# A change to a kernel

A Trainium2 kernel in raw Bass. Each change is traced through the code before it is run; then its result is given, and at the end why.

## The inputs

From the reference program:

~~~python
D_MODEL = 1024
BATCH = 1
SEQ = 256
DEPTH = 1
MEM_LEN = 256
EPS = 1e-6
CHUNK = 64
SSD_D_INNER = D_MODEL
SSD_HEAD_DIM = 64
SSD_HEADS = SSD_D_INNER // SSD_HEAD_DIM
SSD_GROUPS = 2
SSD_STATE = 128
SSD_CONV = 4
SSD_CONV_CH = SSD_D_INNER + 2 * SSD_GROUPS * SSD_STATE
DT_MIN = 1e-3
DT_MAX = 1e-1
GLA_HEADS = 4
GLA_DK = D_MODEL // 2
GLA_DV = D_MODEL
GLA_HEAD_K = GLA_DK // GLA_HEADS
GLA_HEAD_V = GLA_DV // GLA_HEADS
GLA_GATE_RANK = 16
GLA_TAU = 16.0
XATTN_HEADS = 4
XATTN_HEAD_DIM = D_MODEL // XATTN_HEADS
D_FF = -((-8 * D_MODEL) // (3 * 256)) * 256
IN_SIZES = (SSD_D_INNER, SSD_CONV_CH, SSD_HEADS,
            GLA_DK, GLA_DK, GLA_DV, GLA_DV, GLA_GATE_RANK,
            D_MODEL, D_MODEL)
IN_WIDTH = sum(IN_SIZES)
DEPTH_2 = 2
N_META = 16
N_MIXERS = 2
SB_HEADS = 16
SB_HEAD_DIM = D_MODEL // SB_HEADS
Q_BLOCK = 128
LRU_WIDTH = D_MODEL
LRU_BLOCKS = 8
LRU_BLOCK_DIM = LRU_WIDTH // LRU_BLOCKS
CONV_WIDTH = 4
LRU_C = 8.0
D_FF_2 = 4 * D_MODEL
def setup_inputs(seed=0):
    out = dict(first_inputs(seed))
    for name, value in second_inputs(seed + 1).items():
        if name != "x":
            out[name + "_2"] = value
    return out
def setup_inputs(seed=0):
    import zlib
    import numpy as np
    out = dict(_drawn_inputs(seed))
    spreads = {}
    factors = {'ssd_conv_b': 3.063,
     'ssd_norm': 4.524,
     'gla_b_a': 8.0,
     'gla_norm': 7.939,
     'norm_xattn': 8.0,
     'norm_mem': 8.0,
     'norm_ffn': 3.404,
     'norm_mix_2': 3.08,
     'lru_conv_b_2': 23.107,
     'lru_b_rg_2': 114.941,
     'lru_b_ig_2': 29.187,
     'norm_final_2': 23.511,
     'norm_mlp_2': 4.298}
    for name, (base, spread) in spreads.items():
        noise = np.random.default_rng([zlib.crc32(name.encode()), seed]).standard_normal(out[name].shape)
        drawn = base * np.exp(spread * noise) if base else spread * noise
        out[name] = __import__('jax').numpy.asarray(drawn.astype(out[name].dtype))
    for name, factor in factors.items():
        out[name] = (out[name] * factor).astype(out[name].dtype)
    return out
~~~

## The kernel

This version passes the check below. Parts that the changes do not touch are left out, as marked.

~~~python
from contextlib import ExitStack
import concourse.bass as bass
from concourse import mybir
P = 128
F32 = mybir.dt.float32
F32R = mybir.dt.float32r
BF16 = mybir.dt.bfloat16
U32 = mybir.dt.uint32
SIGN = 1 << 31
ALU = mybir.AluOpType
ACT = mybir.ActivationFunctionType
AX = mybir.AxisListType.X
D = 1024
KB = D // P
T1 = 256
META = 16
T2 = T1 + META
EPS = 1e-6
CHUNK = 64
NCH = T1 // CHUNK
SSD_HEADS = 16
GLA_HEADS = 4
XH = 4
SBH = 16
FFN_KB = 22
MLP_KB = 32
RING = 4
BIG = 1e30
KPAD = 3 * P
PAIRS = SBH // 2
ZC = 768
QC = ZC // 2
PHASES = [
    ("xbc", 12, 12), ("q", 4, 4), ("k", 4, 4), ("v", 8, 8), ("z", 8, 8), ("r", 8, 8), ("gs", 8, 8),
    ("gg", 8, 8), ("ups", 8, 8), ("upg", 8, 8), ("wo", 8, 8), ("xk", 8, 8), ("xq", 8, 8), ("xv", 8, 8),
    ("xo", 8, 8), ("ffi", 44, 44), ("ffo", 22, 8), ("sq", 8, 8), ("sk", 8, 8), ("sv", 8, 8),
    ("so", 8, 8), ("up0", 32, 32), ("dn0", 32, 8), ("rec", 8, 8), ("gate", 8, 8),
    ("lo", 8, 8), ("up1", 32, 32), ("dn1", 32, 8), ("rgig", 2, 16),
]
TURNS = []
for _phase in PHASES:
    if _phase[0] == "gate":
        TURNS.append(("gate", 8, 24))
    elif _phase[0] == "sq":
        TURNS.append(("sqk", 16, 16))
    elif _phase[0] not in ("sk", "rgig"):
        TURNS.append(_phase)
UNITS = {}
OUTS = {}
_u = _e = 0
for _name, _n, _o in TURNS:
    UNITS[_name], OUTS[_name] = (_u, _n), _e
    _u += _n
    _e += _o
NU = _u
WOVEN = UNITS["sqk"][0]
REC_OUT = [OUTS["rec"] + n for n in (0, 1, 2, 3, 4, 5, 6, 15)]
GATE_OUT = [OUTS["rec"] + n for n in (16, 17, 26, 27, 28, 29, 30, 31)]
RG_OUT = [OUTS["rec"] + n for n in (7, 9, 11, 13, 18, 20, 22, 24)]
def source(u):
    if WOVEN <= u < WOVEN + 16:
        return WOVEN + 8 * ((u - WOVEN) % 2) + (u - WOVEN) // 2
    return u
MISC = ["st_mix", "gate0", "gate1", "ctok", "cb0", "cb1", "xt0", "xt1", "xt2", "xt3",
        "kht0", "kht1", "att0", "att1", "u0", "u1", "u2", "u3", "u4", "u5", "o0", "o1", "st_ssd", "o2", "o3",
        "st_gla0", "st_gla1", "st_mem", "st_xattn", "pt0", "pt1", "pt2", "pt3",
        "st_ffn", "st_sb", "st_fin1", "st_mlp0", "st_lru", "st_mlp1", "st_fin2"]
R = {name: n for n, name in enumerate(MISC)}
GROUPS = [(("gate0", "gate1"), (3, 0)),
          (("cb0", "cb1", "xt0", "xt1", "xt2", "xt3"), (3, 0, 1, 2, 3, 2))]
BANK = {name: 3 for name in MISC}
FREE = dict(R)
for _names, _banks in GROUPS:
    for _i, _name in enumerate(_names):
        BANK[_name] = _banks[_i]
        FREE[_name] = max([R[_names[0]]] + [R[_names[_j]] + 1 for _j in range(_i) if _banks[_j] == _banks[_i]])
BANK["st_fin1"], FREE["st_fin1"] = 2, R["st_sb"]
OPER = {name: n for n, name in enumerate(["mix", "xattn", "ffn", "sb", "mlp0", "lru", "mlp1"])}
STAT = {name: n for n, name in enumerate(["mix", "xattn", "ffn", "fin1", "mlp0", "lru", "mlp1", "fin2"])}
SUMS = {name: {"mix": 4, "fin2": KB - 2}.get(name, KB - 1) for name in STAT}
SUM0 = {name: sum(SUMS[x] for x in list(STAT)[:n]) for name, n in STAT.items()}
PARAMS = [("mix", 8), ("mem", 8), ("xattn", 8), ("ffn", 8), ("fin1", 8), ("sb", 8), ("mlp0", 8),
          ("lru", 8), ("mlp1", 8), ("fin2", 8), ("convw", 48), ("convb", 12), ("dskip", 8),
          ("ssdn", 8), ("glan", 2), ("glab", 4), ("dtb", 1), ("alog", 1), ("lconvw", 32),
          ("lconvb", 8), ("brg", 8), ("big", 8), ("lam", 8)]
PC = {}
_c = 0
for _name, _n in PARAMS:
    PC[_name] = _c
    _c += _n
NPAR = _c
CONV_AT = [c + c // 2 + 1 for c in range(12)]
SILU_AT = [11 + 2 * c // 3 for c in range(12)]
def blk(t, b, lo, hi):
    if isinstance(b, int):
        return t[:, b, lo:hi]
    return t[:, bass.ds(b, 1), lo:hi].rearrange("p o n -> p (o n)")
def col(t, c):
    if isinstance(c, int):
        return t[:, c:c + 1]
    return t[:, bass.ds(c, 1)]
def blocks_kernel(nc, w, wsmall, wa2, par, xT, memT, metaT, out):
    with ExitStack() as ctx:
        def sb(name, shape, dt=F32, stack=ctx):
            return stack.enter_context(nc.sbuf_tensor(name, shape, dt))
        def sem(name):
            return ctx.enter_context(nc.semaphore(name))
        raw = sb("raw", [P, RING, 1024])
        whi = sb("whi", [P, RING, KB, P], F32R)
        wlo = sb("wlo", [P, RING, KB, P], F32R)
        hT = sb("hT", [P, KB, T2])
        xh = sb("xh", [P, KB, T2], F32R)
        xl = sb("xl", [P, KB, T2], F32R)
        yh = sb("yh", [P, KB, T2], F32R)
        yl = sb("yl", [P, KB, T2], F32R)
        sq = sb("sq", [P, KB, T2])
        pr = sb("pr", [P, NPAR])
        ident = sb("ident", [P, P])
        mean1024 = sb("mean1024", [P, P])
        mean512 = sb("mean512", [P, P])
        mean256 = sb("mean256", [P, P])
        minus = sb("minus", [P, P])
        tri = sb("tri", [P, P])
        ntri = sb("ntri", [P, P], F32R)
        nones = sb("nones", [P, P], F32R)
        cmask2 = sb("cmask2", [P, 2, P], BF16)
        cmask16 = sb("cmask16", [P, SBH, META], BF16)
        identb = sb("identb", [P, P], BF16)
        bigm = sb("bigm", [P, P], BF16)
        rt = sb("rt", [P, T2])
        rstd = sb("rstd", [P, T2])
        rstdh = sb("rstdh", [P, T2])
        rtt = sb("rtt", [P, 3])
        rtok = sb("rtok", [P, 3])
        t4 = sb("t4", [P, 4, T2])
        small = sb("small", [P, 96])
        halfc = small[:, 0:60]
        expa = small[0:16, 60:61]
        dec = small[:, 64:80].rearrange("p (h c) -> p h c", h=4)
        s1 = ExitStack()
        convin = sb("convin", [P, 12, 3 + T1], stack=s1)
        xc = sb("xc", [P, 12, T1], stack=s1)
        qf = sb("qf", [P, 4, T1], stack=s1)
        kf = sb("kf", [P, 4, T1], stack=s1)
        kt = sb("kt", [P, 4, T1], stack=s1)
        bcn = sb("bcn", [P, 4, T1], stack=s1)
        etmp = sb("etmp", [P, 4, T1], stack=s1)
        khk = sb("khk", [P, 2, 512], stack=s1)
        vt = sb("vt", [P, 2, D], stack=s1)
        sz = sb("sz", [P, KB, T1], stack=s1)
        sr = sb("sr", [P, KB, T1], stack=s1)
        sg1 = sb("sg1", [P, KB, T1], stack=s1)
        sg2 = sz
        xk_ = sb("xdt", [P, 2, D], stack=s1)
        csn = sb("csn", [16, 384], stack=s1)
        cs2 = sb("cs2", [P, 384], F32R, stack=s1)
        sel2 = sb("sel2", [P, SSD_HEADS], F32R, stack=s1)
        ctok = sb("ctok", [P, 4, 16], stack=s1)
        wsh = sb("wsh", [P, KB, 48], F32R, stack=s1)
        wsl = sb("wsl", [P, KB, 48], F32R, stack=s1)
        flat = xk_[:, :, :].rearrange("p a b -> p (a b)")
        smt, xdt, adt, one16, lnb = [flat[:, 256 * n:256 * n + 256] for n in range(5)]
        wsr = flat[:, 1280:1664]
        dtT = flat[:, 1664:1920]
        wa = bcn[:, :, :].rearrange("p a b -> p (a b)")[:, 0:512]
        cflat = convin[:, :, :].rearrange("p a b -> p (a b)")
        y = cflat[:, 0:2048].rearrange("p (b t) -> p b t", b=KB)
        att = cflat[:, 2048:3072].rearrange("p (t h l) -> p t h l", t=2, h=4)
        state = (kf, bcn, etmp)
        o = flat.rearrange("p (b t) -> p b t", b=KB)
        sflat = sq[:, :, :].rearrange("p a b -> p (a b)")
        CB = sflat[:, 0:768].rearrange("p (g l) -> p g l", g=2)
        L = sflat[:, 768:1920].rearrange("p (n l) -> p n l", n=3)
        ry = kt[:, 0:2, :]
        ro = khk[:, :, :].rearrange("p a b -> p (a b)").rearrange("p (h t) -> p h t", h=4)
        s1.close()
        s2 = ExitStack()
        mem = sb("mem", [P, KB, T1], stack=s2)
        memsq = sb("memsq", [P, KB, T1], stack=s2)
        memh = sb("memh", [P, KB, T1], F32R, stack=s2)
        meml = sb("meml", [P, KB, T1], F32R, stack=s2)
        xkT = sb("xkT", [P, KB, T1], stack=s2)
        xqT = sb("xqT", [P, KB, T1], stack=s2)
        xv = sb("xv", [P, 2, D], stack=s2)
        prob = sb("prob", [P, 2, 2, T1], stack=s2)
        probT = sb("probT", [P, XH, 2, T1], stack=s2)
        mx = sb("mx", [P, XH, 2], stack=s2)
        sums = sb("sums", [P, XH, 2], stack=s2)
        rsum = sb("rsum", [P, XH, 2], stack=s2)
        rstdm = sb("rstdm", [P, T1], stack=s2)
        s2.close()
        s3 = ExitStack()
        hh = sb("hh", [P, MLP_KB, T2], F32R, stack=s3)
        hl = sb("hl", [P, MLP_KB, T2], F32R, stack=s3)
        sqb = sb("sqb", [P, KB, T2], stack=s3)
        both = sb("both", [P, KB], stack=s3)
        mtok = sb("mtok", [P, KB, META], stack=s3)
        s3.close()
        s4 = ExitStack()
        rtf = sb("rtf", [P, T1], stack=s4)
        sqT = sb("sqT", [P, KB, T2], stack=s4)
        skT = sb("skT", [P, KB, KPAD], stack=s4)
        sv = sb("sv", [P, 3, D], stack=s4)
        svT = sb("svT", [P, 2, KPAD], stack=s4)
        sp = sb("sp", [P, ZC], stack=s4)
        softp = sb("softp", [P, 2, ZC], stack=s4)
        softh = sb("softh", [P, 2, ZC], F32R, stack=s4)
        softl = sb("softl", [P, 2, ZC], F32R, stack=s4)
        wT = sb("wT", [P, PAIRS + 1, ZC], stack=s4)
        zq = wT[:, PAIRS, :].rearrange("r (g k) -> r g k", g=2)
        rdiag = sq[:, 0, 0:2 * P].rearrange("p (t c) -> p t c", t=2)
        sqt = t4[:, 0, 0:256].rearrange("p (n q) -> p n q", n=PAIRS)
        tvt = [t4[:, 1, 0:256], t4[0:64, 2, 0:P]]
        s4.close()
        s5 = ExitStack()
        recin = sb("recin", [P, KB, 3 + T2], stack=s5)
        uu = sb("uu", [P, KB, T2], stack=s5)
        thr = sb("thr", [P, KB, T2], stack=s5)
        thi = sb("thi", [P, KB, T2], stack=s5)
        aa = sb("aa", [P, KB, T2], stack=s5)
        gg = sb("gg", [P, KB, T2], stack=s5)
        sb("below", [P, 4480], stack=s5)
        half = sb("half", [P, 32], stack=s5)
        rgw = sb("rgw", [P, 2, D], stack=s5)
        s5.close()
        acc = ctx.enter_context(nc.psum_tensor("acc", [P, 4, 512], F32))
        mix = ctx.enter_context(nc.psum_tensor("mix", [P, 4, 512], F32))
        zflat = mix[:, :, :].rearrange("p b c -> p (b c)")
        ztail = zflat[:, 0:ZC]
        zpair = [mix[:, 2 * n:2 * n + 2, 0:QC] for n in range(2)]
        turned = [acc[:, 0, 288:480], mix[:, 1, 128:192]]
        tails = [(0, 6, turned[0].rearrange("p (a q) -> p a q", q=2 * META)),
                 (6, 8, turned[1].rearrange("p (a q) -> p a q", q=2 * META))]
        tailv = [mix[:, 0, 0:256], mix[0:64, 1, 0:P]]
        def packed(tile):
            n = tile.shape[1] * T1
            return tile[:, :, :].rearrange("p a b -> p (a b)")[:, 0:n].rearrange("p (a b) -> p a b", b=T1)
        xh1, xl1, yh1, yl1, hh1, hl1 = [packed(tile) for tile in (xh, xl, yh, yl, hh, hl)]
        def operands(T):
            return (xh1, xl1) if T == T1 else (xh, xl)
        def hidden(T):
            return (hh1, hl1) if T == T1 else (hh, hl)
        MISCB = 3
        xbank = (2, 0, 1, 2)
        landed = [sem(f"landed{j}") for j in range(RING)]
        hi_ready, lo_ready, unit_done = sem("hi_ready"), sem("lo_ready"), sem("unit_done")
        evacuated = [sem(f"evacuated{j}") for j in range(4)]
        misc_ready, misc_free = sem("misc_ready"), sem("misc_free")
        head_ready, head_free = sem("head_ready"), sem("head_free")
        y_ready, y_free = sem("y_ready"), sem("y_free")
        consts = sem("consts")
        par_in, x_in, x2_in, meta_in, ws_in, wa_in, mem_in = [sem(n) for n in
            ("par_in", "x_in", "x2_in", "meta_in", "ws_in", "wa_in", "mem_in")]
        xh_ready, xl_ready, sq_ready = sem("xh_ready"), sem("xl_ready"), sem("sq_ready")
        rstd_ready, rstdh_ready = sem("rstd_ready"), sem("rstdh_ready")
        sum_ready, msum_ready = sem("sum_ready"), sem("msum_ready")
        ws_ready, wsl_ready = sem("ws_ready"), sem("wsl_ready")
        small_done, small_read = sem("small_done"), sem("small_read")
        th_ready, silu_done = sem("th_ready"), sem("silu_done")
        conv_step, conv_th, conv_out = sem("conv_step"), sem("conv_th"), sem("conv_out")
        conv_first = sem("conv_first")
        dt_step, dt_act = sem("dt_step"), sem("dt_act")
        sums_hi, sums_lo = sem("sums_hi"), sem("sums_lo")
        gla_step, gla_act = sem("gla_step"), sem("gla_act")
        M_ready, att_sel = sem("M_ready"), sem("att_sel")
        n_sq, n_r, n_y, o_step = sem("n_sq"), sem("n_r"), sem("n_y"), sem("o_step")
        n_sums = sem("n_sums")
        yh_ready, yl_ready, merged = sem("yh_ready"), sem("yl_ready"), sem("merged")
        memh_ready, meml_ready, memsq_ready = sem("memh_ready"), sem("meml_ready"), sem("memsq_ready")
        sm_step, pv_done = sem("sm_step"), sem("pv_done")
        hid_ready, hh_ready, hl_ready = sem("hid_ready"), sem("hh_ready"), sem("hl_ready")
        sbconsts, sbzero, sb_abs, sb_act, soft_ready, softh_ready, softl_ready, tri_ready, wT_ready = [sem(n) for n in
            ("sbconsts", "sbzero", "sb_abs", "sb_act", "soft_ready", "softh_ready", "softl_ready", "tri_ready",
             "wT_ready")]
        tail_done = sem("tail_done")
        svT_ready, svt_done = sem("svT_ready"), sem("svt_done")
        tv_done, tv_ready = sem("tv_done"), sem("tv_ready")
        sqt_ready, tq_done, tq_ready = sem("sqt_ready"), sem("tq_done"), sem("tq_ready")
        both_ready, meta_ready, metah_ready, metal_ready, metasq_ready, sqb_ready, sumb_ready = [sem(n) for n in
            ("both_ready", "meta_ready", "metah_ready", "metal_ready", "metasq_ready", "sqb_ready", "sumb_ready")]
        fin_step, out_done = sem("fin_step"), sem("out_done")
        scaled_h, diag_ready, spread_done = sem("scaled_h"), sem("diag_ready"), sem("spread_done")
        lru_step, lru_done, rg_in, lru_zero, lam_step = [sem(n) for n in
            ("lru_step", "lru_done", "rg_in", "lru_zero", "lam_step")]
        tap_done, conv_done, loga_ready, drive_step, scan_done, tanh_done, decay_done, root_done = [sem(n) for n in
            ("tap_done", "conv_done", "loga_ready", "drive_step", "scan_done", "tanh_done", "decay_done", "root_done")]
        def g(name, b=0):
            return col(pr, PC[name] + b)
        block = ctx.enter_context(nc.Block())
        @block.sync
        def _(sp_):
            sp_.dma_start(raw[:, 0, :], w[0, :, :]).then_inc(landed[0], 16)
            sp_.dma_start(hT[:, 0:4, META:T2], xT[:, 0:4, :]).then_inc(x_in, 16)
            sp_.dma_start(hT[:, 4:8, META:T2], xT[:, 4:8, :]).then_inc(x2_in, 16)
            sp_.dma_start(raw[:, 1, :], w[1, :, :]).then_inc(landed[1], 16)
            sp_.dma_start(wsr, wsmall).then_inc(ws_in, 16)
            for j in range(2, RING):
                sp_.dma_start(raw[:, j, :], w[j, :, :]).then_inc(landed[j], 16)
            def straight(first, stop):
                with sp_.Fori(first, stop) as i:
                    for j in range(RING):
                        sp_.wait_ge(lo_ready, 4 * i + (j - 3))
                        sp_.dma_start(raw[:, j, :], w[bass.ds(4 * i + j, 1), :, :].rearrange("o p n -> (o p) n"))\
                           .then_inc(landed[j], 16)
            def reordered(first, stop):
                for u in range(first * RING, stop * RING):
                    sp_.wait_ge(lo_ready, u - 3)
                    sp_.dma_start(raw[:, u % RING, :], w[source(u), :, :]).then_inc(landed[u % RING], 16)
            straight(1, WOVEN // RING)
            reordered(WOVEN // RING, (WOVEN + 15) // RING + 1)
            straight((WOVEN + 15) // RING + 1, NU // RING)
            for u in range(NU // RING * RING, NU):
                sp_.wait_ge(lo_ready, u - 3)
                sp_.dma_start(raw[:, u % RING, :], w[u, :, :]).then_inc(landed[u % RING], 16)
            for b in range(0, KB, 2):
                sp_.wait_ge(fin_step, KB + b // 2 + 1)
                sp_.dma_start(out[:, b, :], hT[:, b, META:T2]).then_inc(out_done, 16)
            sp_.wait_ge(out_done, 16 * KB)
        @block.gpsimd
        def _(pool):
            for tile, value in ((ident, 0.0), (mean1024, 1.0 / D), (mean512, 1.0 / 512), (mean256, 1.0 / 256),
                                (identb, 0.0), (bigm, 0.0)):
                pool.memset(tile[:, :], value).then_inc(consts, 1)
            pool.memset(convin[:, :, 0:3], 0.0).then_inc(consts, 1)
            pool.memset(kt[:, :, :], 1.0).then_inc(consts, 1)
            pool.memset(one16[0:16, :], 1.0).then_inc(consts, 1)
            pool.memset(khk[:, 0, 0:384], 0.0).then_inc(consts, 1)
            pool.wait_ge(consts, 10)
            pool.tensor_copy(cs2[:, :], khk[:, 0, 0:384]).then_inc(consts, 1)
            ktc = kt[:, :, :].rearrange("p a (c s) -> p (a c) s", s=CHUNK)
            pool.memset(ktc[:, :, 0:1], 0.0).then_inc(consts, 1)
            for tile in (ident, identb):
                pool.affine_select(out=tile[:, :], in_=tile[:, :], compare_op=ALU.not_equal, fill=1.0, base=0,
                                   pattern=[[-1, P]], channel_multiplier=1).then_inc(consts, 1)
            pool.affine_select(out=bigm[:, :], in_=bigm[:, :], compare_op=ALU.is_ge, fill=BIG, base=0,
                               pattern=[[1, P]], channel_multiplier=-1).then_inc(consts, 1)
            for tile, value in ((minus[:, :], -1.0), (tri[:, :], -1.0), (cmask2[:, :, :], 0.0), (cmask16[:, :, :], 0.0)):
                pool.memset(tile, value).then_inc(sbconsts, 1)
            pool.wait_ge(sbconsts, 4)
            pool.affine_select(out=tri[:, :], in_=tri[:, :], compare_op=ALU.is_ge, fill=0.0, base=0,
                               pattern=[[-1, P]], channel_multiplier=1).then_inc(sbconsts, 1)
            for tile, n, q in ((cmask2, 2, P), (cmask16, SBH, META)):
                pool.affine_select(out=tile[:, :, :], in_=tile[:, :, :], compare_op=ALU.is_gt, fill=-BIG, base=0,
                                   pattern=[[0, n], [1, q]], channel_multiplier=-1).then_inc(sbconsts, 1)
            pool.wait_ge(sbconsts, 7)
            for tile, exact in ((tri, ntri), (minus, nones)):
                pool.tensor_copy(exact[:, :], tile[:, :]).then_inc(sbconsts, 1)
            def masked_decay(h):
                if h == 0:
                    pool.wait_ge(misc_free, R["cb1"] + 1)
                pool.wait_ge(head_free, h + 1)
                pool.tensor_tensor(L[:, h % 3, :], L[:, h % 3, :], CB[:, h // 8, :], ALU.mult).then_inc(M_ready, 1)
            for h in range(10):
                masked_decay(h)
            for t in range(2):
                pool.wait_ge(misc_free, R[f"att{t}"] + 1)
                a = att[:, t, :, :]
                pool.affine_select(out=a, in_=a, compare_op=ALU.is_ge, fill=0.0, base=0,
                                   pattern=[[0, 4], [1, P]], channel_multiplier=-1).then_inc(att_sel, 1)
                pool.wait_ge(att_sel, 2 * t + 1)
                pool.affine_select(out=a[:, :, CHUNK:P], in_=a[:, :, CHUNK:P], compare_op=ALU.is_ge, fill=0.0,
                                   base=-CHUNK, pattern=[[0, 4], [0, CHUNK]], channel_multiplier=1)\
                    .then_inc(att_sel, 1)
                for h in ((10, 11), (12, 13, 14, 15))[t]:
                    masked_decay(h)
            for b in range(KB):
                pool.wait_ge(yh_ready, b + 1)
                pool.tensor_tensor(yl1[:, b, 0:T1], y[:, b, :], yh1[:, b, 0:T1].bitcast(F32), ALU.subtract)\
                    .then_inc(yl_ready, 1)
            pool.wait_ge(unit_done, UNITS["sqk"][0])
            pool.memset(sqt, 0.0).then_inc(sbzero, 1)
            pool.memset(svT[:, :, T2:KPAD], 0.0).then_inc(sbzero, 1)
            pool.memset(zq[:, :, T2:KPAD], 0.0).then_inc(sbzero, 1)
            pool.wait_ge(unit_done, UNITS["rec"][0])
            pool.memset(recin[:, :, 0:3], 0.0).then_inc(lru_zero, 1)
        @block.tensor
        def _(pe):
            def products(dst, slot, n, rh, rl, first, last):
                nc.tensor.matmul(dst, whi[:, slot, n, :], rh, start=first, stop=False)
                nc.tensor.matmul(dst, whi[:, slot, n, :], rl, start=False, stop=False)
                return nc.tensor.matmul(dst, wlo[:, slot, n, :], rh, start=False, stop=last)
            def high_products(dst, slot, n, rh, rl, first):
                nc.tensor.matmul(dst, whi[:, slot, n, :], rh, start=first, stop=False)
                nc.tensor.matmul(dst, whi[:, slot, n, :], rl, start=False, stop=False)
            def low_products(dst, slot, blocks, rh, last):
                for k in blocks:
                    ins = nc.tensor.matmul(dst, wlo[:, slot, k, :], rh(k), start=False, stop=last and k == KB - 1)
                return ins
            def unit(phase, m, j, ah, al, T, turn=None, ready=None):
                u0, e0 = UNITS[phase][0], OUTS[phase]
                if ready is None:
                    pe.wait_ge(hi_ready, m + (u0 + 1))
                else:
                    pe.wait_ge(lo_ready, m + (u0 + 1))
                if turn is None:
                    if (e0 + m) // 4:
                        pe.wait_ge(evacuated[j], (e0 + m) // 4)
                else:
                    pe.wait_ge(evacuated[j], turn + e0 // 4)
                if ready is not None:
                    for k in range(KB):
                        pe.wait_ge(ready[0], ready[1] + k + 1)
                        last = products(acc[:, j, 0:T], (u0 + j) % 4, k, ah[:, k, 0:T], al[:, k, 0:T],
                                        k == 0, k == KB - 1)
                    last.then_inc(unit_done, 1)
                    return
                for k in range(KB):
                    high_products(acc[:, j, 0:T], (u0 + j) % 4, k, ah[:, k, 0:T], al[:, k, 0:T], k == 0)
                pe.wait_ge(lo_ready, m + (u0 + 1))
                low_products(acc[:, j, 0:T], (u0 + j) % 4, range(KB), lambda k: ah[:, k, 0:T], True)\
                    .then_inc(unit_done, 1)
            def project(phase, ah, al, T, ready=None, statistics=None):
                first = 0
                if statistics is not None:
                    first = 1
                    for j in range(4):
                        unit(phase, j, j, ah, al, T, ready=ready if j == 0 else None)
                        if j == 0:
                            statistics()
                with pe.Fori(first, UNITS[phase][1] // 4) as i:
                    for j in range(4):
                        unit(phase, 4 * i + j, j, ah, al, T, turn=i, ready=ready if j == 0 else None)
# ... lines 423 to 439 left out
            def misc_bank(name):
                if FREE[name]:
                    pe.wait_ge(misc_free, FREE[name])
                return mix[:, BANK[name], :]
# ... lines 444 to 453 left out
            def stream_stats(stat, T, tiles=()):
                pe.wait_ge(sum_ready, SUM0[stat] + SUMS[stat])
                mean_squares("st_" + stat, [sq[:, KB - 1, :]], T, tiles)
# ... lines 457 to 469 left out
            def operand(norm):
                return xl_ready, KB * OPER[norm]
# ... lines 472 to 491 left out
            def dt_by_token():
                dst = misc_bank("ctok")
                pe.wait_ge(dt_step, 5)
                for n, src in enumerate((csn[:, 0:P], csn[:, P:2 * P], dtT[0:16, 0:P], dtT[0:16, P:2 * P])):
                    last = nc.tensor.transpose(dst[:, 16 * n:16 * n + 16], src, ident[0:16, 0:16])
                last.then_inc(misc_ready, 1)
            def cb(grp):
                dst = misc_bank(f"cb{grp}")
                pe.wait_ge(conv_out, 12)
                nc.tensor.matmul(dst[:, 0:256], xc[:, 8 + grp, 0:P], xc[:, 10 + grp, :], start=True, stop=True)
                nc.tensor.matmul(dst[:, 256:384], xc[:, 8 + grp, P:2 * P], xc[:, 10 + grp, P:2 * P],
                                 start=True, stop=True).then_inc(misc_ready, 1)
            def x_by_token(n):
                t, hf = divmod(n, 2)
                dst = misc_bank(f"xt{n}")
                for i in range(4):
                    last = nc.tensor.transpose(dst[:, P * i:P * i + P], xc[:, 4 * hf + i, P * t:P * t + P], ident[:, :])
                last.then_inc(misc_ready, 1)
# ... lines 510 to 535 left out
            def kh_by_token(t):
                dst = misc_bank(f"kht{t}")
                pe.wait_ge(gla_step, 6)
                for h in range(GLA_HEADS):
                    last = nc.tensor.transpose(dst[:, P * h:P * h + P], etmp[:, h, P * t:P * t + P], ident[:, :])
                last.then_inc(misc_ready, 1)
            def gla_scores(t):
                dst = misc_bank(f"att{t}")
                for h in range(GLA_HEADS):
                    last = nc.tensor.matmul(dst[:, P * h:P * h + P], kt[:, h, P * t:P * t + P],
                                            qf[:, h, P * t:P * t + P], start=True, stop=True)
                last.then_inc(misc_ready, 1)
# ... lines 548 to 643 left out
            def mem_stats():
                pe.wait_ge(msum_ready, KB - 1)
                mean_squares("st_mem", [memsq[:, KB - 1, :]], T1, tiles1)
# ... lines 647 to 705 left out
            HB = SSD_HEADS + XH
# ... lines 707 to 735 left out
            def tail_scores():
                pe.wait_ge(wT_ready, PAIRS - 1)
                pe.wait_ge(sqt_ready, 2)
                for p in range(PAIRS):
                    at = 32 * (p % 4)
                    last = nc.tensor.matmul(mix[at:at + 32, p // 4, 0:T2], sqt[:, p, :], skT[:, p, 0:T2],
                                            start=True, stop=True, skip_group_check=True)
                last.then_inc(tq_done, 1)
# ... lines 744 to 799 left out
            def tail_turn(part):
                pe.wait_ge(tv_ready, part + 1)
                if part == 0:
                    nc.tensor.transpose(turned[0][:, 0:P], tvt[0][:, 0:P], ident[:, :])
                    last = nc.tensor.transpose(turned[0][:, P:192], tvt[0][0:64, P:256], ident[0:64, 0:64])
                else:
                    last = nc.tensor.transpose(turned[1], tvt[1], ident[0:64, 0:64])
                last.then_inc(tail_done, 1)
            def value_unit(n):
                unit("sv", n, n % 4, xh, xl, T2)
            def values_by_token(n):
                pe.wait_ge(svT_ready, n + 1)
                for t in range(3):
                    last = nc.tensor.transpose(acc[:, n % 4, P * t:P * t + P], svT[:, n % 2, P * t:P * t + P], ident[:, :])
                last.then_inc(svt_done, 1)
# ... lines 815 to 847 left out
            def so_part(m, first, stop):
                pe.wait_ge(lo_ready, u0 + m + 1)
                pe.wait_ge(evacuated[m], OUTS["so"] // 4)
                pe.wait_ge(yl_ready, 40 if first else 37)
                for k in range(first, stop):
                    last = products(acc[:, m, 0:T2], (u0 + m) % 4, k, yh[:, k, :], yl[:, k, :], k == 0, k == KB - 1)
                if first:
                    last.then_inc(unit_done, 1)
# ... lines 856 to 868 left out
            def mlp(n, T):
                project(f"up{n}", *operands(T), T, operand(f"mlp{n}"),
                        statistics=lambda: stream_stats(f"mlp{n}", T))
                with pe.Fori(0, 2) as i:
                    for m in range(4):
                        deep4(f"dn{n}", m, i, T)
            def deep4(phase, m, i, T):
                u0, e0 = UNITS[phase][0], OUTS[phase]
                hid0 = FFN_KB + MLP_KB * (phase == "dn1")
                pe.wait_ge(evacuated[m], i + e0 // 4)
                for k in range(MLP_KB):
                    if k % 8 == 0:
                        pe.wait_ge(lo_ready, 16 * i + (u0 + 4 * m + k // 8 + 1))
                    if m == 0:
                        pe.wait_ge(hl_ready, hid0 + k + 1)
                    last = products(acc[:, m, 0:T], (u0 + k // 8) % 4, k % 8, hidden(T)[0][:, k, 0:T], hidden(T)[1][:, k, 0:T],
                                    k == 0, k == MLP_KB - 1)
                    if k % 8 == 7:
                        last.then_inc(unit_done, 1)
# ... lines 888 to 904 left out
            def rec_unit(m, ready=None):
                lru_unit(UNITS["rec"][0] + m, REC_OUT[m], 0, ready)
            def gate_unit(m):
                lru_unit(UNITS["gate"][0] + m, GATE_OUT[m], META)
            def lru_gates(b):
                pe.wait_ge(conv_done, b + 1)
                for i in range(2):
                    n = RG_OUT[b] + i
                    pe.wait_ge(evacuated[n % 4], n // 4)
                    nc.tensor.matmul(acc[:, n % 4, 0:T2], rgw[:, i, P * b:P * b + P], uu[:, b, :], start=True, stop=True)\
                        .then_inc(lru_done, 1)
# ... lines 916 to 950 left out
        def halves(x):
            return x.rearrange("k (h q) -> k h q", h=2)
        @block.scalar
        def _(act):
            def split_hi(base, units=0):
                j = base % 4
                act.wait_ge(landed[j], units * 4 + 16 * (base // 4 + 1))
                if base >= RING:
                    act.wait_ge(unit_done, units + (base - 3))
                act.activation(whi[:, j, :, :].rearrange("p k c -> p (k c)"), raw[:, j, :], ACT.Copy)\
                    .then_inc(hi_ready, 1)
            def square(b, T):
                act.activation(blk(sq, b, 0, T), blk(hT, b, T2 - T, T2), ACT.Square).then_inc(sq_ready, 1)
            def operand(norm, b, T):
                act.activation(blk(operands(T)[0], b, 0, T), blk(hT, b, T2 - T, T2), ACT.Copy,
                               scale=col(pr, b + PC[norm])).then_inc(xh_ready, 1)
                square(b, T)
# ... lines 968 to 976 left out
            def load_tables(tables):
                act.add_instruction(mybir.InstLoadActFuncSet(act_func_set_id=tables, name=nc.get_next_instruction_name(),
                                                             engine=mybir.EngineType.Activation))
            def units_loop(phase, body=None):
                u0, n = UNITS[phase]
                with act.Fori(0, n // 4) as i:
                    for j in range(4):
                        split_hi(u0 + j + 4, 4 * i)
                        if body is not None:
                            body(i, j)
# ... lines 987 to 1007 left out
            def softplus_abs(x, dst, done):
                act.activation(dst, x, ACT.Abs).then_inc(done, 1)
            def softplus_exp(dst, done, n):
                act.wait_ge(done, n + 1)
                act.activation(dst, dst, ACT.Exp, scale=-1.0).then_inc(done, 1)
            def softplus_log(dst, done, n):
                act.wait_ge(done, n + 2)
                act.activation(dst, dst, ACT.Ln, bias=1.0).then_inc(done, 1)
            def softplus_of(x, dst, done, n):
                softplus_abs(x, dst, done)
                softplus_exp(dst, done, n)
                softplus_log(dst, done, n)
# ... lines 1020 to 1137 left out
            def merge(i, j):
                act.wait_ge(merged, 4 * i + (j + 1))
                act.activation(blk(yh1, 4 * i + j, 0, T1), blk(sg1, 4 * i + j, 0, T1), ACT.Copy, scale=0.5)\
                    .then_inc(yh_ready, 1)
            units_loop("upg", merge)
            act.wait_ge(mem_in, 16)
            def after_wo(i, j):
                b = 4 * i + j
                act.activation(blk(memh, b, 0, T1), blk(mem, b, 0, T1), ACT.Copy, scale=col(pr, b + PC["mem"]))\
                    .then_inc(memh_ready, 1)
                act.activation(blk(memsq, b, 0, T1), blk(mem, b, 0, T1), ACT.Square).then_inc(memsq_ready, 1)
# ... lines 1149 to 1158 left out
            def values_hi(h):
                act.wait_ge(y_ready, 8 + h + 1)
                for vb in range(2):
                    act.activation(yh1[:, 2 * h + vb, 0:T1], mix[:, xbank[h], 256 * vb:256 * vb + 256], ACT.Copy)\
                        .then_inc(yh_ready, 1)
# ... lines 1164 to 1192 left out
            def swiglu(i, j):
                if j % 2 == 0:
                    act.wait_ge(evacuated[j], i + (OUTS["ffi"] // 4 + 1))
                    act.activation(t4[:, j + 1, 0:T1], t4[:, j, 0:T1], ACT.Tanh).then_inc(th_ready, 1)
                else:
                    act.wait_ge(hid_ready, 4 * i + (j + 1))
                    act.activation(blk(hh1, 2 * i + j // 2, 0, T1), t4[:, j, 0:T1], ACT.Copy).then_inc(hh_ready, 1)
# ... lines 1200 to 1224 left out
            HB = SSD_HEADS + XH
            load_tables(6)
            def soft_terms(p):
                act.wait_ge(sb_abs, p + 1)
                act.activation(sp[:, :], sp[:, :], ACT.Exp).then_inc(sb_act, 1)
                act.wait_ge(sb_act, 2 * p + 1)
                act.activation(sp[:, :], sp[:, :], ACT.Ln, bias=1.0).then_inc(sb_act, 1)
            def soft_hi(p):
                act.wait_ge(soft_ready, p + 1)
                if p >= 2:
                    act.wait_ge(tri_ready, p - 1)
                act.activation(softh[:, p % 2, :], softp[:, p % 2, :], ACT.Copy).then_inc(softh_ready, 1)
            def weights(p):
                act.wait_ge(tri_ready, p + 1)
                if p < PAIRS:
                    act.activation(halves(wT[:, p, :]), zpair[p % 2], ACT.Exp).then_inc(wT_ready, 1)
                else:
                    act.activation(wT[:, p, :], ztail, ACT.Exp).then_inc(wT_ready, 1)
            def sqk_hi(n):
                split_hi(UNITS["sqk"][0] + n + 4)
            def sv_hi(n):
                split_hi(UNITS["sv"][0] + n + 4)
            def values_out(n):
                act.wait_ge(svt_done, n + 1)
                act.activation(sv[:, :, P * n:P * n + P], acc[:, n % 4, 0:3 * P].rearrange("p (t c) -> p t c", t=3),
                               ACT.Copy).then_inc(evacuated[n % 4], 1)
# ... lines 1251 to 1270 left out
            def pairs_out(n):
                act.wait_ge(pv_done, 2 * n + 2)
                act.activation(yh[:, 2 * n:2 * n + 2, 0:T1], mix[:, 3 - n, :].rearrange("p (a q) -> p a q", a=2),
                               ACT.Copy).then_inc(yh_ready, 1)
            def tails_out(part):
                first, stop, src = tails[part]
                act.wait_ge(tail_done, part + 1)
                for h in range(2):
                    o_ = slice(64 * h, 64 * h + 64)
                    act.activation(yh[o_, first:stop, T1:T2], src[o_, :, META * h:META * h + META], ACT.Copy)\
                        .then_inc(yh_ready, 1)
            def tail_copy(part):
                act.wait_ge(tv_done, part + 1)
                act.activation(tvt[part], tailv[part], ACT.Copy).then_inc(tv_ready, 1)
# ... lines 1285 to 1297 left out
            def mlp_up(n, T):
                def body(i, j):
                    act.wait_ge(evacuated[j], i + (OUTS[f"up{n}"] // 4 + 1))
                    act.activation(t4[:, j, 0:T], t4[:, j, 0:T], ACT.Square).then_inc(hid_ready, 1)
                    act.wait_ge(hid_ready, 4 * i + (2 * FFN_KB + MLP_KB * n + j + 1))
                    act.activation(blk(hidden(T)[0], 4 * i + j, 0, T), t4[:, j, 0:T], ACT.Copy).then_inc(hh_ready, 1)
                return body
# ... lines 1305 to 1319 left out
            def last_tap(m):
                n = REC_OUT[m]
                act.wait_ge(evacuated[n % 4], n // 4 + 1)
                act.activation(uu[:, m, :], recin[:, m, 3:3 + T2], ACT.Identity, scale=col(pr, PC["lconvw"] + 24 + m),
                               bias=g("lconvb", m)).then_inc(tap_done, 1)
            def gelu(b):
                n = GATE_OUT[b]
                act.wait_ge(evacuated[n % 4], n // 4 + 1)
                act.activation(gg[:, b, 0:T1], gg[:, b, 0:T1], ACT.Gelu_apprx_tanh).then_inc(th_ready, 1)
            def gate_tanh(b):
                for i, dst in enumerate((thr, thi)):
                    n = RG_OUT[b] + i
                    act.wait_ge(lru_done, 2 * b + i + 1)
                    act.activation(dst[:, b, :], acc[:, n % 4, 0:T2], ACT.Tanh, scale=0.5,
                                   bias=half[:, 8 * i + b:8 * i + b + 1]).then_inc(evacuated[n % 4], 1)
            def log_tanh(part):
                q = slice(4 * part, 4 * part + 4)
                act.wait_ge(loga_ready, 4 * part + 4)
                act.activation(fl(thr[:, q, :]), fl(aa[:, q, :]), ACT.Tanh, scale=0.5).then_inc(tanh_done, 1)
            def decay(part):
                q = slice(4 * part, 4 * part + 4)
                act.wait_ge(tanh_done, part + 1)
                act.activation(fl(aa[:, q, :]), fl(aa[:, q, :]), ACT.Exp).then_inc(decay_done, 1)
            def root(part):
                q = slice(4 * part, 4 * part + 4)
                act.wait_ge(tanh_done, part + 1)
                act.activation(fl(thr[:, q, :]), fl(thr[:, q, :]), ACT.Sqrt, scale=-0.25).then_inc(root_done, 1)
            def out_hi(b):
                act.wait_ge(merged, 8 + b + 1)
                act.activation(yh1[:, b, 0:T1], gg[:, b, 0:T1], ACT.Copy).then_inc(yh_ready, 1)
# ... lines 1350 to 1402 left out
        def _(dve):
            def split_lo(base, units=0):
                j = base % 4
                dve.wait_ge(hi_ready, units + (base + 1))
                dve.tensor_tensor(wlo[:, j, :, :].rearrange("p k c -> p (k c)"), raw[:, j, :],
                                  whi[:, j, :, :].rearrange("p k c -> p (k c)").bitcast(F32), ALU.subtract)\
                    .then_inc(lo_ready, 1)
            def operand_lo(norm, b, T, n):
                dve.wait_ge(xh_ready, n + 1)
                dve.scalar_tensor_tensor(out=blk(operands(T)[1], b, 0, T), in0=blk(hT, b, T2 - T, T2), scalar=col(pr, b + PC[norm]),
                                         in1=blk(operands(T)[0], b, 0, T).bitcast(F32), op0=ALU.mult, op1=ALU.subtract)\
                    .then_inc(xl_ready, 1)
# ... lines 1415 to 1424 left out
            def add_squares(src, b, T, src_ready, base, done, n):
                dve.wait_ge(src_ready, base + b + 1)
                if b > 1:
                    dve.wait_ge(done, n + b - 1)
                dve.tensor_tensor(src[:, b, 0:T], src[:, b, 0:T], src[:, b - 1, 0:T], ALU.add).then_inc(done, 1)
            def add_stream_squares(stat, b, T):
                if 0 < b <= SUMS[stat]:
                    add_squares(sq, b, T, sq_ready, KB * STAT[stat], sum_ready, SUM0[stat])
# ... lines 1433 to 1470 left out
            def token_scaled(dst, m, tiles):
                c = 128 * m
                for t in range(2):
                    dve.tensor_scalar(dst[:, t, c:c + 256], acc[:, m % 4 + t, 0:256], rtok[:, t:t + 1], None, ALU.mult)\
                        .then_inc(evacuated[m % 4 + t], 1)
# ... lines 1476 to 1501 left out
            def gla_norm(b):
                dve.wait_ge(n_r, 2 + b // 4)
                dve.scalar_tensor_tensor(out=o[:, b, :], in0=o[:, b, :], scalar=g("glan", b % 2), in1=ro[:, b // 2, :],
                                         op0=ALU.mult, op1=ALU.mult).then_inc(o_step, 1)
                dve.wait_ge(o_step, b + 1)
                dve.wait_ge(silu_done, 16)
                dve.tensor_tensor(o[:, b, :], o[:, b, :], sr[:, b, :], ALU.mult).then_inc(n_y, 1)
            def conv_tap(c, tap):
                if tap == 2:
                    dve.wait_ge(conv_first, c + 1)
                else:
                    dve.wait_ge(conv_step, 3 * c + 3 - tap)
                dve.scalar_tensor_tensor(out=xc[:, c, :], in0=convin[:, c, tap:tap + T1],
                                         scalar=halfc[:, 12 * tap + c:12 * tap + c + 1], in1=xc[:, c, :],
                                         op0=ALU.mult, op1=ALU.add).then_inc(conv_step, 1)
# ... lines 1517 to 1689 left out
            def merge(i, j):
                b = 4 * i + j
                dve.scalar_tensor_tensor(out=t4[:, j, 0:T1], in0=blk(sg2, b, 0, T1), scalar=1.0, in1=acc[:, j, 0:T1],
                                         op0=ALU.add, op1=ALU.mult).then_inc(evacuated[j], 1)
                dve.wait_ge(evacuated[j], i + (OUTS["upg"] // 4 + 1))
                s = blk(sg1, b, 0, T1)
                dve.tensor_tensor(s, s, t4[:, j, 0:T1], ALU.add).then_inc(merged, 1)
            def merge_lo(i, j):
                b = 4 * i + j
                dve.wait_ge(yh_ready, 4 * i + (16 + j + 1))
                dve.scalar_tensor_tensor(out=blk(yl1, b, 0, T1), in0=blk(sg1, b, 0, T1), scalar=0.5,
                                         in1=blk(yh1, b, 0, T1).bitcast(F32), op0=ALU.mult, op1=ALU.subtract)\
                    .then_inc(yl_ready, 1)
# ... lines 1703 to 1734 left out
            def values_lo(h):
                for vb in range(2):
                    dve.wait_ge(yh_ready, 24 + 2 * h + 2)
                    dve.tensor_tensor(yl1[:, 2 * h + vb, 0:T1], mix[:, xbank[h], 256 * vb:256 * vb + 256],
                                      yh1[:, 2 * h + vb, 0:T1].bitcast(F32), ALU.subtract).then_inc(yl_ready, 1)
# ... lines 1740 to 1773 left out
            def swiglu_lo(i, j):
                if j % 2:
                    b = 2 * i + j // 2
                    dve.wait_ge(hh_ready, b + 1)
                    dve.tensor_tensor(blk(hl1, b, 0, T1), t4[:, j, 0:T1], blk(hh1, b, 0, T1).bitcast(F32), ALU.subtract)\
                        .then_inc(hl_ready, 1)
# ... lines 1780 to 1818 left out
            def stream_normed(first):
                for b in range(first, first + 4):
                    h = hT[:, b, META:T2]
                    dve.scalar_tensor_tensor(out=h, in0=h, scalar=g("fin1", b), in1=rstdh[:, 0:T1], op0=ALU.mult,
                                             op1=ALU.mult).then_inc(fin_step, 1)
            def stream_rms():
                dve.wait_ge(misc_free, R["st_fin1"] + 1)
                dve.reciprocal(rstdh[:, 0:T1], rtf[:, :]).then_inc(rstd_ready, 1)
                norms[0] += 1
                dve.wait_ge(rstd_ready, norms[0])
            inverse_rms("sb", T2)
            HB = SSD_HEADS + XH
            def query_rows(n):
                j = n % 4
                dve.wait_ge(unit_done, UNITS["sqk"][0] + n + 1)
                dve.scalar_tensor_tensor(out=sqT[:, n // 2, :], in0=acc[:, j, 0:T2], scalar=0.125, in1=rstd[:, :],
                                         op0=ALU.mult, op1=ALU.mult).then_inc(evacuated[j], 1)
            def key_rows(n):
                j = n % 4
                dve.wait_ge(unit_done, UNITS["sqk"][0] + n + 1)
                dve.tensor_tensor(skT[:, n // 2, 0:T2], acc[:, j, 0:T2], rstd[:, :], ALU.mult)\
                    .then_inc(evacuated[j], 1)
                split_lo(UNITS["sqk"][0] + n + 4)
            def soft_abs(p):
                dve.wait_ge(head_ready, HB + p + 1)
                if p < PAIRS:
                    dve.tensor_scalar(halves(sp[:, :]).bitcast(U32), zpair[p % 2].bitcast(U32), SIGN, None,
                                      ALU.bitwise_or).then_inc(sb_abs, 1)
                else:
                    dve.tensor_scalar(sp[:, :].bitcast(U32), ztail.bitcast(U32), SIGN, None, ALU.bitwise_or)\
                        .then_inc(sb_abs, 1)
            def soft_sum(p):
                dve.wait_ge(sb_act, 2 * p + 2)
                if p < PAIRS:
                    dve.scalar_tensor_tensor(out=halves(softp[:, p % 2, :]), in0=zpair[p % 2], scalar=0.0,
                                             in1=halves(sp[:, :]), op0=ALU.max, op1=ALU.add).then_inc(soft_ready, 1)
                else:
                    dve.scalar_tensor_tensor(out=softp[:, p % 2, :], in0=ztail, scalar=0.0, in1=sp[:, :], op0=ALU.max,
                                             op1=ALU.add).then_inc(soft_ready, 1)
            def soft_lo(p):
                dve.wait_ge(softh_ready, p + 1)
                dve.tensor_tensor(softl[:, p % 2, :], softp[:, p % 2, :], softh[:, p % 2, :].bitcast(F32), ALU.subtract)\
                    .then_inc(softl_ready, 1)
            def values(n):
                if n == 0:
                    dve.wait_ge(sbzero, 3)
                if n >= 2:
                    dve.wait_ge(svt_done, n - 1)
                dve.wait_ge(unit_done, UNITS["sv"][0] + n + 1)
                dve.tensor_tensor(svT[:, n % 2, 0:T2], acc[:, n % 4, 0:T2], rstd[:, :], ALU.mult).then_inc(svT_ready, 1)
                split_lo(UNITS["sv"][0] + n + 4)
# ... lines 1870 to 1896 left out
            def pairs_lo(n):
                dve.wait_ge(yh_ready, 32 + (1, 2, 3, 6)[n])
                y_ = slice(2 * n, 2 * n + 2)
                dve.tensor_tensor(yl[:, y_, 0:T1], mix[:, 3 - n, :].rearrange("p (a q) -> p a q", a=2),
                                  yh[:, y_, 0:T1].bitcast(F32), ALU.subtract).then_inc(yl_ready, 1)
            def tails_lo(part):
                first, stop, src = tails[part]
                dve.wait_ge(yh_ready, 32 + (5, 8)[part])
                for h in range(2):
                    o_ = slice(64 * h, 64 * h + 64)
                    dve.tensor_tensor(yl[o_, first:stop, T1:T2], src[o_, :, META * h:META * h + META],
                                      yh[o_, first:stop, T1:T2].bitcast(F32), ALU.subtract).then_inc(yl_ready, 1)
# ... lines 1909 to 1918 left out
            def mlp_up(n, T):
                def body(i, j):
                    dve.scalar_tensor_tensor(out=t4[:, j, 0:T], in0=acc[:, j, 0:T], scalar=0.0, in1=rstd[:, 0:T],
                                             op0=ALU.max, op1=ALU.mult).then_inc(evacuated[j], 1)
                def lo_part(i, j):
                    b = 4 * i + j
                    dve.wait_ge(hh_ready, 4 * i + (FFN_KB + MLP_KB * n + j + 1))
                    dve.tensor_tensor(blk(hidden(T)[1], b, 0, T), t4[:, j, 0:T], blk(hidden(T)[0], b, 0, T).bitcast(F32), ALU.subtract)\
                        .then_inc(hl_ready, 1)
                def lagged(i, j):
                    body(i, j)
                    if j:
                        lo_part(i, j - 1)
# ... lines 1932 to 1958 left out
            def conv_tap(b, tap):
                if tap == 2:
                    dve.wait_ge(tap_done, b + 1)
                else:
                    dve.wait_ge(lru_step, 2 * b + 2 - tap)
                dve.scalar_tensor_tensor(out=uu[:, b, :], in0=recin[:, b, tap:tap + T2],
                                         scalar=col(pr, b + (PC["lconvw"] + 8 * tap)), in1=uu[:, b, :],
                                         op0=ALU.mult, op1=ALU.add).then_inc(lru_step if tap else conv_done, 1)
            def rec_in(m):
                n = REC_OUT[m]
                dve.wait_ge(unit_done, UNITS["rec"][0] + m + 1)
                dve.tensor_tensor(recin[:, m, 3:3 + T2], acc[:, n % 4, 0:T2], rstd[:, :], ALU.mult)\
                    .then_inc(evacuated[n % 4], 1)
            def gate_in(b):
                n = GATE_OUT[b]
                dve.wait_ge(unit_done, UNITS["gate"][0] + b + 1)
                dve.tensor_tensor(gg[:, b, 0:T1], acc[:, n % 4, 0:T1], rstd[:, META:T2], ALU.mult)\
                    .then_inc(evacuated[n % 4], 1)
            def log_decay(b):
                n = RG_OUT[b]
                dve.wait_ge(evacuated[n % 4], n // 4 + 1)
                dve.tensor_scalar(aa[:, b, :], thr[:, b, :], 1.0, negc[:, b:b + 1], ALU.add, ALU.mult)\
                    .then_inc(loga_ready, 1)
            def driven(part):
                q = slice(4 * part, 4 * part + 4)
                n = RG_OUT[4 * part + 3] + 1
                dve.wait_ge(evacuated[n % 4], n // 4 + 1)
                dve.scalar_tensor_tensor(out=fl(thi[:, q, :]), in0=fl(thi[:, q, :]), scalar=1.0, in1=fl(uu[:, q, :]),
                                         op0=ALU.add, op1=ALU.mult).then_inc(drive_step, 1)
# ... lines 1988 to 1995 left out
            def scan(b):
                dve.wait_ge(drive_step, 3 + 3 * (b // 4))
                dve.tensor_tensor_scan(uu[:, b, :], aa[:, b, :], thi[:, b, :], 0.0, ALU.mult, ALU.add)\
                    .then_inc(scan_done, 1)
            def out_hi(b):
                dve.wait_ge(scan_done, b + 1)
                dve.wait_ge(th_ready, 32 + FFN_KB + b + 1)
                dve.tensor_tensor(gg[:, b, 0:T1], uu[:, b, META:T2], gg[:, b, 0:T1], ALU.mult).then_inc(merged, 1)
            def out_lo(b):
                dve.wait_ge(yh_ready, 40 + b + 1)
                dve.tensor_tensor(yl1[:, b, 0:T1], gg[:, b, 0:T1], yh1[:, b, 0:T1].bitcast(F32), ALU.subtract)\
                    .then_inc(yl_ready, 1)
            r0, g0, lo0 = UNITS["rec"][0], UNITS["gate"][0], UNITS["lo"][0]
            def rec_step(m):
                rec_in(m)
                if m:
                    conv_tap(m - 1, 1)
                split_lo(r0 + m + 4)
                conv_tap(m, 2)
                if m:
                    conv_tap(m - 1, 0)
# ... lines 2017 to 2096 left out
    def cols(a):
        return a.reshape(8, 128, -1, 128).transpose(2, 1, 0, 3).reshape(-1, 128, 1024)
    def deep(a):
        b = a.reshape(-1, 128, 8, 128).transpose(2, 0, 1, 3).reshape(-1, 8, 128, 128)
        return b.transpose(0, 2, 1, 3).reshape(-1, 128, 1024)
# ... lines 2102 to 2124 left out
    def put(name, a):
        a = np.asarray(a).reshape(-1, a.shape[-1])
        for t, row in enumerate(a):
            n = row.size // 128
            out[:, PC[name] + t * n:PC[name] + (t + 1) * n] = row.reshape(n, 128).T
# ... lines 2130 to 2140 left out
def kernel(**inputs):
# ... lines 2142 to 2145 left out
    def tokens(a):
        return np.ascontiguousarray(a.T.reshape(8, 128, -1).transpose(1, 0, 2))
# ... lines 2148 to 2153 left out
    ins = {n: nc.dram_tensor(n, a.shape, mybir.dt.from_np(a.dtype), kind="ExternalInput").ap()
           for n, a in arrays.items()}
    out = nc.dram_tensor("out", (128, 8, 256), F32, kind="ExternalOutput").ap()
# ... lines 2157 to 2160 left out
~~~

## The check

Each version is built for the chip and then run in the instruction-level simulator with its race detector on. The run must end, and the outputs must be finite and agree with the reference within bounds. A version can fail by a data race, a semaphore race, a deadlock, NaN or inf, wrong values, a read of memory that it has not written, or a refusal by the build. The simulator fills memory that was never written with NaN and refuses most reads of bytes that still belong to an earlier tile.

## Change 1, to the kernel above

~~~diff
--- before.py
+++ after.py
@@ -190,8 +190,8 @@
         rstdm = sb("rstdm", [P, T1], stack=s2)
         s2.close()
         s3 = ExitStack()
-        hh = sb("hh", [P, MLP_KB, T2], F32R, stack=s3)
-        hl = sb("hl", [P, MLP_KB, T2], F32R, stack=s3)
+        hh = sb("hh", [P, MLP_KB, 288], F32R, stack=s3)
+        hl = sb("hl", [P, MLP_KB, 288], F32R, stack=s3)
         sqb = sb("sqb", [P, KB, T2], stack=s3)
         both = sb("both", [P, KB], stack=s3)
         mtok = sb("mtok", [P, KB, META], stack=s3)
~~~

### Trace

1. The diff has one hunk.
   - `hh` goes from `[P, 32, 272]` to `[P, 32, 288]` F32R.
   - `hl` takes the same change. Both lie in overlay `s3`, and `sqb`, `both` and `mtok` follow them. No semaphore, bank or instruction changes.

2. Space. Base tiles in bytes:
   - raw, whi, wlo 49152; hT 8704; xh..yl 34816; sq 8704
   - pr 228*4 = 912; eight 512-byte matrices 4096; cmask2, cmask16, identb, bigm 1536
   - rt, rstd, rstdh 3264; rtt and rtok 24; t4 4352; small 384
   
   The total is 115944. `s1` is 12432+12288+20480+4096+8192+24576+8192+3072+64+256+3072 = 96720. The sum is 212664, against 208 KiB = 212992 (the Trainium skill's SBUF page gives about 208 KiB usable). Old `s3` is 78880 and new `s3` is 82976. Both are below 96720, so `s1` still sets the peak and space closes.

3. Shapes. `blk(hidden(T)[0], b, 0, T)` slices 0:272 of a 288 row, which is legal. `packed` takes `n = 32*256 = 8192` of 9216 flat elements, so `hh1` and `hl1` stay contiguous views inside their tiles. Element alignment holds. Nothing changes in the arithmetic.

4. New offsets inside the overlay: hh 0..36864, hl 36864..73728, sqb 73728..82432, both 82432..82464, mtok 82464..82976. Before, hl ended at 69632.

5. FFN against `s2`. `hl1` with 22 blocks now covers 36864..59392. In `s2`, prob starts at 57344. Do the new writes at 57344..59392 meet a live prob? Writes of `hl1` belong to ffi, whose unit results follow xo on the PE. The Trainium skill's TensorE page says matmuls complete in program order, so the earlier prob transposes are finished. This closes, subject to the omitted swiglu body.

6. Meta tiles against `s4`. `sqb`, `both` and `mtok` end at 82976. `wT` begins at 58880, and `zq` is its ninth row, 83456..86528. Pool's early memset of `zq[:, :, T2:KPAD]` starts above 83456, so it misses mtok by at least 480 bytes. Earlier `wT` rows are written only after scores. The point where `mtok` is written is left out; its new place falls in `s1`'s xdt (82080..90272) instead of sg1. Not decidable further.

7. MLP against `s4`. The hidden writes come from up0, after so. softl, wT and sv are read by the attention, which is done before so's last products. This closes through PE order and `unit_done`.

8. MLP against `s5`. Offsets: recin 8800, uu to 17504, thr to 26208, thi to 34912, aa to 43616, gg to 52320, `below` (4480*4 = 17920) to 70240, half 70240..70368, rgw 70368..78560. The spacer `below` put half and rgw above the old hl end, 69632, with 608 bytes to spare. The new hl reaches 73728.

9. mlp0 runs with T2, since rec reads 272 columns. hl blocks are 1152 bytes apart:
   - block 0: 36864..37952
   - block 16: 55296..56384
   - block 28: 69120..70208, just below half
   - block 29: 70272..71360, over half and rgw
   - block 31: 72576..73664, inside `rgw[:, 0, :]`
   
   So `lo_part` for b = 29, 30, 31 writes half/rgw bytes, and `deep4` reads them as `hidden(T)[1][:, k, 0:T]` for all eight outputs.

10. When are half and rgw written? The `rg_in` load and its waits are left out, as is half's writer. Two schedules are possible. If the load and half's writes wait for the last dn0 unit, the overlap is harmless. But recin, which really lies under hh, has exactly that wait: `pool.wait_ge(unit_done, UNITS["rec"][0])`. A 17920-byte unused tile serves a purpose only when half and rgw are filled while hidden buffers are live. The lower bound is after wT's use, because wT also covers 70240..78560. That puts the load around the mlp0 phase.

11. With such a load, does anything order it against hl? The printed hl writers wait on `hh_ready`, and the printed hl readers wait on `lo_ready`, `hl_ready` and `evacuated`. None waits on `rg_in`. The DMA write of rgw and the DVE writes or PE reads of blocks 29 to 31 are therefore unordered in these lines. The Trainium skill's DMA page says only the full completion increment orders a transfer. Values would be damaged as well: `lru_gates` would read overwritten weights, or dn0 would read weights as residuals.

12. mlp1 uses T1: `hl1` covers 36864..69632 and stays clear of 70240. It adds no fault.

13. Ranking: the overlap of hl blocks 29..31 with half and rgw comes first, as a data race between the gate-weight load and mlp0's hidden low parts. Wrong values are second, if some omitted wait orders the load earlier. A pass remains only if the load follows dn0. The forecast is a data race.

Verdict before the run: it fails with a data race (chance of passing: 10 in 100).

### Result

The version failed with a data race.

~~~text
RaceCondition: Single-core race (core 0)
WRITE(rgw) without proper synchronization with prior op WRITE(hl) which is DVE instruction #924, but this WRITE is only synchronized with DVE instructions through #923. The current op is SDMA packets on HWDGE queue of Activation (qActDynamicHW) engines 0,1,2,3,4,5,6,7,8,9,10,11,12,13,14,15 (#4 on engine 0).
Prior Instruction I-11433 : DVE TensorTensor out=[dt.float32r@hl_set:R[DVE_tmp_11442][[9216, 128], [1, 272]]] in=[dt.float32@t4_set+544:[[1088, 128], [1, 272]], dt.float32@hh_set:R[DVE_tmp_11440][[9216, 128], [1, 272]]] op=AluOpType.subtract  update:S[hl_ready]++1
Current Instruction I-9183 : ACT DMACopy out=[dt.float32@rgw_set:[[2048, 128], [1, 1024]]] in=[dt.float32@w_set+47972352:[[1024, 128], [1, 1024]]] queue=qActDynamicHW mode=Copy oob_is_err=True cce_op=AluOpType.bypass single_packet=False ant_dge_precooked=True  update:S[rg_in]+=16
~~~

## Trying a fix

Steps 9 and 11 found this. Instruction I-9183, the ACT queue's load of `rgw`, is ordered after DVE only through #923; #924 (I-11433) is a subtract into `hl`. Widened rows end at 73728, beyond `half` at 70240, so the spacer `below` must grow.

~~~diff
--- before.py
+++ after.py
@@ -220,5 +220,5 @@
         aa = sb("aa", [P, KB, T2], stack=s5)
         gg = sb("gg", [P, KB, T2], stack=s5)
-        sb("below", [P, 4480], stack=s5)
+        sb("below", [P, 8552], stack=s5)
         half = sb("half", [P, 32], stack=s5)
         rgw = sb("rgw", [P, 2, D], stack=s5)
~~~

The spacer now ends at 52320 + 34208 = 86528, so half takes 86528..86656 and rgw 86656..94848. That clears hl at 73728, mtok at 82976 and wT at 86528. Only finished s1 tiles (xdt, csn, cs2, sel2, ctok, wsh) share those bytes, and the `s1` peak stands. The residual risk is an omitted late use of one of these tiles, or a second fault from the shifted mtok; both look unlikely. Chance of passing: 92 in 100.

The patched version passed the check.

The run confirms that moving `half` and `rgw` clear of the enlarged `hl` removes the race. The patched version was not run on a chip. This cures the fault, and the 288-wide rows stay. It gives up room: `s5` now ends at 94848, about 1,900 bytes below the `s1` peak. That the `s1` tiles under `rgw` were finished rested on left-out lines; the passing run bears it out for this check.

## Why change 1 failed

The deciding rule comes from the message and the code: two writes to the same bytes need an order, and this pair has none. Before the change the lines needed none, because `hl` ended at 69632 and `half` began 608 bytes above it.

A chip could be harmed too. `deep4` reads blocks 29 to 31 as residuals, and a load that lands after they are written but before those reads replaces them with gate weights. A load landing before the DVE write loses weights that `lru_gates` needs. Neither outcome was run.

The trace in hindsight. The forecast was right. Steps 8, 9 and 11 decided it, and they hold. Step 10 rested on the left-out `rg_in` load and inferred its time from the spacer's purpose; the message agrees with that inference, since the load is ordered only through DVE #923. Step 11 left two directions of damage open. The message puts the load after the `hl` write, which fits residuals overwritten by weights, though no output values were compared. The wrong values ranked second in step 13 would come from the same overlap, and the patched version does not have it. The patched version settles the `mtok` doubt of step 6 for this check: it keeps that new place and passes.

To carry over. When a tile in an overlay grows, recompute its end, and the places of the tiles after it, against every tile of the other overlays, those placed by a hand-sized spacer included. Then check what orders the accesses to any bytes that newly overlap, loads included.
